# A change to a kernel

A Trainium2 kernel in Tile for eight cores. Each change is traced through the code before it is run; then its result is given, and at the end why.

## The inputs

From the reference program:

~~~python
D_MODEL = 1024
BATCH = 1
SEQ = 256
DEPTH = 2
CHUNK = 64
Q_BLOCK = 128
FOX_HEADS = 4
FOX_HEAD_DIM = 64
SB_HEADS = 4
SB_HEAD_DIM = 64
GDN_HEADS = 4
GDN_KEY_DIM = 128
GDN_VAL_DIM = 128
CONV_WIDTH = 4
FOX_W = FOX_HEADS * FOX_HEAD_DIM
SB_W = SB_HEADS * SB_HEAD_DIM
GDN_KW = GDN_HEADS * GDN_KEY_DIM
GDN_VW = GDN_HEADS * GDN_VAL_DIM
MIX_W = FOX_W + SB_W + GDN_VW
N_BRANCH = 3
FFN_HIDDEN = 2816
N_SUBLAYERS = 3
IN_SIZES = (FOX_W, FOX_W, FOX_W, FOX_HEADS,
            SB_W, SB_W, SB_W,
            2 * GDN_KW + GDN_VW, GDN_HEADS, GDN_HEADS,
            GDN_VW,
            N_BRANCH * D_MODEL)
IN_COLS = sum(IN_SIZES)
DEEPNORM_ALPHA = (2.0 * DEPTH) ** 0.25
DEEPNORM_BETA = (8.0 * DEPTH) ** -0.25
LN_EPS = 1e-5
RMS_EPS = 1e-6
kernel_name = 'hybrid_fox_sb_gdn_macaron_deepnorm'
_drawn_inputs = setup_float32
def setup_float32(seed: int = 0) -> dict:
    key = jax.random.key(0)
    ks = jax.random.split(key, 20)
    f32 = jnp.float32
    def nrm(k, shape, s):
        return jax.random.normal(k, shape, f32) * s
    x = nrm(ks[0], (BATCH, SEQ, D_MODEL), 1.0)
    c = nrm(ks[1], (BATCH, D_MODEL), 1.0)
    w_ada = nrm(ks[2], (DEPTH, D_MODEL, N_SUBLAYERS * 3 * D_MODEL), 0.2 * D_MODEL ** -0.5)
    b_ada = nrm(ks[3], (DEPTH, N_SUBLAYERS * 3 * D_MODEL), 0.02)
    ln_g = 1.0 + nrm(ks[4], (DEPTH, N_SUBLAYERS, D_MODEL), 0.02)
    ln_b = nrm(ks[5], (DEPTH, N_SUBLAYERS, D_MODEL), 0.02)
    ffn_w_up = nrm(ks[6], (DEPTH, 2, D_MODEL, 2 * FFN_HIDDEN), D_MODEL ** -0.5)
    ffn_w_down = nrm(ks[7], (DEPTH, 2, FFN_HIDDEN, D_MODEL), DEEPNORM_BETA * FFN_HIDDEN ** -0.5)
    w_in = nrm(ks[8], (DEPTH, D_MODEL, IN_COLS), D_MODEL ** -0.5)
    b_forget = jax.random.uniform(ks[9], (DEPTH, FOX_HEADS), f32, 1.0, 5.0)
    conv_w = nrm(ks[10], (DEPTH, CONV_WIDTH, 2 * GDN_KW + GDN_VW), CONV_WIDTH ** -0.5)
    gdn_a_log = jnp.log(jax.random.uniform(ks[11], (DEPTH, GDN_HEADS), f32, 1.0, 16.0))
    dt = jnp.exp(jax.random.uniform(ks[12], (DEPTH, GDN_HEADS), f32, math.log(1e-3), math.log(1e-1)))
    gdn_dt_bias = dt + jnp.log(-jnp.expm1(-dt))
    gdn_norm_g = 1.0 + nrm(ks[13], (DEPTH, GDN_VAL_DIM), 0.02)
    w_branch = jnp.concatenate([nrm(ks[14], (DEPTH, FOX_W, D_MODEL), FOX_W ** -0.5),
                                nrm(ks[15], (DEPTH, SB_W, D_MODEL), SB_W ** -0.5),
                                nrm(ks[16], (DEPTH, GDN_VW, D_MODEL), GDN_VW ** -0.5)], axis=1)
    w_o = nrm(ks[17], (DEPTH, D_MODEL, D_MODEL), DEEPNORM_BETA * D_MODEL ** -0.5)
    return {'x': x, 'c': c, 'w_ada': w_ada, 'b_ada': b_ada, 'ln_g': ln_g, 'ln_b': ln_b,
            'ffn_w_up': ffn_w_up, 'ffn_w_down': ffn_w_down, 'w_in': w_in, 'b_forget': b_forget,
            'conv_w': conv_w, 'gdn_a_log': gdn_a_log, 'gdn_dt_bias': gdn_dt_bias,
            'gdn_norm_g': gdn_norm_g, 'w_branch': w_branch, 'w_o': w_o}
def setup_float32(seed=0):
    import zlib
    import numpy as np
    out = dict(_drawn_inputs(seed))
    spreads = {}
    factors = {'b_ada': 3.203, 'gdn_norm_g': 8.0}
    for name, (base, spread) in spreads.items():
        noise = np.random.default_rng([zlib.crc32(name.encode()), seed]).standard_normal(out[name].shape)
        drawn = base * np.exp(spread * noise) if base else spread * noise
        out[name] = __import__('jax').numpy.asarray(drawn.astype(out[name].dtype))
    for name, factor in factors.items():
        out[name] = (out[name] * factor).astype(out[name].dtype)
    return out
def setup_inputs():
    return {k: jnp.asarray(v).astype(jnp.bfloat16) for k, v in setup_float32(0).items()}
~~~

## The kernel

This version passes the check below. Parts that the changes do not touch are left out, as marked.

~~~python
import numpy as np
import ml_dtypes
from concourse import mybir
import concourse.bass as bass
BF = mybir.dt.bfloat16
F32 = mybir.dt.float32
AF = mybir.ActivationFunctionType
OP = mybir.AluOpType
AX = mybir.AxisListType
GROUP = [list(range(8))]
ALL8 = ("core_a", "core_b", "hbm")
H4 = ("core_a", "core_b")
ALPHA = float((2.0 * 2) ** 0.25)
LN_EPS = 1e-5
RMS_EPS = 1e-6
# ... lines 16 to 28 left out
def _const_tables():
    i = np.arange(128)[:, None]
    j = np.arange(128)[None, :]
    ident = np.eye(128)
    ones = np.ones((128, 128))
# ... lines 34 to 37 left out
    cols = [ident, ones, m_it] + [m.T for m in levels]
    cb = np.concatenate(cols, axis=1).astype(ml_dtypes.bfloat16)
# ... lines 40 to 44 left out
    for v, (f, lb, g) in enumerate([(0, 0, -1), (0, 0, 1), (1, 0, 0), (0, -1, 0)]):
        sel[0, v], sel[32, v], sel[64, v] = f, lb, g
    sel[:, 7] = RMS_EPS
# ... lines 48 to 50 left out
    return cb, am, sel
def kernel(tc, ins, outs):
    nc = tc.nc
    PE, V, A, P, SP = nc.tensor, nc.vector, nc.scalar, nc.gpsimd, nc.sync
    out = outs[0]
    pid = nc.partition_id()
    head = pid // 2
    half = pid % 2
    cb_np, am_np, sel_np = _const_tables()
    cb_d = nc.inline_tensor(cb_np, name="cbtab")
    am_d = nc.inline_tensor(am_np, name="amtab")
# ... lines 62 to 70 stand in the diff
            for a in after:
                tc.add_manual_dep(p.ins, a.ins.name, nosync, reason="table order")
            return p
        def after_table(inst, p):
            nosync = mybir.DependencyInfo(mybir.DependencyClass.NoSync, mybir.DependencyReason.DATA)
            tc.add_manual_dep(inst.ins, p.ins.name, nosync, reason="table order")
# ... lines 77 to 82 left out
        cb = wt.tile([128, 10 * 128], BF, name="cb")
        am = wt.tile([128, 512], BF, name="am")
        selc = wt.tile([128, 16], F32, name="selc")
        scr = wt.tile([128, 2, 12], BF, name="scr")
        V.memset(vr[:], 0.0)
        SP.dma_start(out=cin[:], in_=ins["c"][0].rearrange("(p k) -> p k", p=128))
        wada_a = wt.tile([128, 8, 2, 128], BF, name="wada_a", tag="wada1", bufs=1)
        wada = [wt.tile([128, 8, n], BF, name=f"wada{q}", tag=f"wada{q // 2}", bufs=1) for q, n in enumerate((384, 512, 1152))]
        wsrc = [ins["w_ada"][l].rearrange("(p k) n -> p k n", p=128) for l in range(2)]
        for j in range(2):
            SP.dma_start(out=wada_a[:, :, j, :], in_=wsrc[0][:, :, bass.ds(pid * 128 + 1024 * j, 128)])
        A.dma_start(out=cb[:, 0:128], in_=cb_d[:, 0:128])
        A.dma_start(out=xs[:], in_=ins["x"][0].rearrange("(t p) d -> p t d", p=128))
        A.dma_start(out=br[:, 0, :], in_=ins["b_ada"][0].rearrange("(j n) -> j n", n=128))
        A.dma_start(out=selc[:], in_=sel_d[:, :])
# ... lines 98 to 101 left out
        def ld(out, in_):
            i = SP.dma_start(out=out, in_=in_)
            if ev[0] is not None:
                tc.add_manual_dep(i.ins, ev[0].ins.name, mybir.DependencyInfo(mybir.DependencyClass.Sync, mybir.DependencyReason.DATA), reason="load window")
# ... lines 106 to 203 left out
        ident = cb[:, 0:128]
        ones = cb[:, 128:256]
# ... lines 206 to 211 left out
        A.activation(out=sc[:], in_=cin[:], func=AF.Silu)
# ... lines 213 to 228 left out
        sca = {}
# ... lines 230 to 246 left out
        def ada_use(q):
# ... lines 248 to 253 left out
            V.tensor_tensor(out=mf[:, sl].rearrange("p (r j) -> p r j", r=8), in0=adar[q][:, :, 0:n], in1=bc[:, sl].rearrange("p (r j) -> p r j", r=8), op=OP.add)
            w0, nw = c0 // 8, n
            mo = wk.tile([128, n], F32, name=f"mo{q}")
            V.tensor_copy(mo[:].unsqueeze(2), mod[:, w0:w0 + n, bass.ds(pid, 1)])
            for w in range(w0, w0 + n):
                i = 3 * l + w // 3
                if i not in sca:
                    sca[i] = wk.tile([128, 3], F32, name=f"sca{i}")
                if w % 3 == 1:
                    V.scalar_tensor_tensor(out=sca[i][:, 0:1], in0=mo[:, w - w0:w - w0 + 1], scalar=1.0, in1=ln_g(i - 1), op0=OP.add, op1=OP.mult)
                elif w % 3 == 2:
                    V.tensor_scalar(out=sca[i][:, 2:3], in0=mo[:, w - w0:w - w0 + 1], scalar1=0.5 if i % 3 != 1 else 1.0, scalar2=0.5 if i % 3 != 1 else 1.0, op0=OP.mult, op1=OP.add)
            for s in subs:
                i = 3 * l + s
                st = absts[i]
                t = wk.tile([128, 8], F32, name=f"m1p{i}")
                P.tensor_scalar(out=t[:], in0=mod[:, 3 * s + 1, :], scalar1=1.0, scalar2=None, op0=OP.add)
                P.tensor_tensor(out=st[:, :, 0], in0=t[:], in1=lnc[:, 8 * i - 8:8 * i], op=OP.mult)
                P.tensor_tensor(out=t[:], in0=t[:], in1=lnc[:, 40 + 8 * i:48 + 8 * i], op=OP.mult)
                P.tensor_tensor(out=st[:, :, 32], in0=t[:], in1=mod[:, 3 * s, :], op=OP.add)
                abst[i] = st
        absts = {}
        for i in range(1, 6):
            absts[i] = wk.tile([128, 8, 33], BF, name=f"abst{i}")
            P.memset(absts[i][:], 0.0)
        def pick_scalars(l):
            rec = adar[0][:, :, 3:15].bitcast(BF)
            for q, row in enumerate((0, 32, 64)):
# ... lines 282 to 291 stand in the diff
                inc = cc.remote_dma_broadcast_einops(out_ap, in_ap, remote_sem=s, repeat=pattern)
                cc.wait_inc(s, inc, acquire=[out_ap])
        def all_to_all(out_ap, in_ap):
            with tc.collective(replica_groups=GROUP, shared_outs=[out_ap], sems=1) as cc:
                (s,) = cc.sems
                inc = cc.remote_dma_broadcast_einops(out_ap, in_ap, remote_sem=s, rearrange="R p S f -> S p R f")
                cc.wait_inc(s, inc, acquire=[out_ap])
        def awb_rows(i, w, base, ncols, name, add=None):
            t = rot.tile([33, ncols], BF, name=name, tag="awb" + str(ncols), bufs=1)
            st = abst[i]
            for c0 in range(0, ncols, 512):
                n = min(512, ncols - c0)
                ps = psum()
                for k in range(8):
                    PE.matmul(ps[0:33, 0:n], lhsT=st[:, k, :], rhs=w[:, k, base + c0:base + c0 + n], start=(k == 0), stop=(k == 7))
                if add is None:
                    A.copy(out=t[:, c0:c0 + n], in_=ps[0:33, 0:n])
                else:
                    V.tensor_tensor(out=t[:, c0:c0 + n], in0=ps[0:33, 0:n], in1=add, op=OP.add)
# ... lines 311 to 315 left out
        m0 = wk.tile([128, 2], F32, name="m0")
        V.tensor_tensor(out=m0[:], in0=pm0[:, 0:2], in1=bo[:], op=OP.add)
        V.tensor_scalar(out=m0[:, 1:2], in0=m0[:, 1:2], scalar1=1.0, scalar2=None, op0=OP.add)
# ... lines 319 to 321 left out
        ax = rot.tile([128, 256], F32, name="ax", tag="ax")
        A.mul(out=ax[:], in_=px[:, 0:256], mul=ALPHA)
        zb = rot.tile([128, 256], BF, name="za", tag="za")
        V.tensor_scalar(out=zb[:], in0=px[:, 0:256], scalar1=m0[:, 1:2], scalar2=m0[:, 0:1], op0=OP.mult, op1=OP.add)
        U = rot.tile([128, 8, 256], BF, name="U", tag="U")
        all_gather(U[:], zb[:], "R p f -> S p R f")
        lnexp, lastx = [None], [None]
        def norm_terms(i, strec):
            st = wk.tile([128, 12], F32, name=f"st{i}")
            V.tensor_reduce(out=st[:, 0:4], in_=strec[:].rearrange("p r f -> p f r"), axis=AX.X, op=OP.add)
            V.tensor_tensor(out=st[:, 8:10], in0=st[:, 0:2], in1=st[:, 0:2], op=OP.mult)
            V.tensor_tensor(out=st[:, 4:6], in0=st[:, 2:4], in1=st[:, 8:10], op=OP.subtract)
            V.tensor_scalar(out=st[:, 4:6], in0=st[:, 4:6], scalar1=LN_EPS, scalar2=None, op0=OP.max)
            after_table(A.activation(out=st[:, 10:12], in_=st[:, 4:6], func=AF.Ln), lnexp[0])
            lastx[0] = A.activation(out=st[:, 6:8], in_=st[:, 10:12], func=AF.Exp, scale=-0.5)
            if i < 6:
                dg = rot.tile([128, 2, 128], F32, name="dg", tag="dg", bufs=1)
                for t in range(2):
                    V.tensor_scalar(out=dg[:, t, :], in0=identf[:], scalar1=st[:, 6 + t:7 + t], scalar2=None, op0=OP.mult)
                pb = psum(tag="B")
                PE.matmul(pb[:, 0:256], lhsT=onesf[:], rhs=dg[:].rearrange("p t n -> p (t n)"), start=True, stop=True)
                rb = rot.tile([128, 256], F32, name="rb", tag="rb")
                A.copy(out=rb[:], in_=pb[:, 0:256])
            mst = msts[i % 2]
            V.tensor_copy(mst[:, :, 0], st[:, 0:2])
            V.tensor_tensor(out=mst[:, :, 32], in0=st[:, 4:6], in1=st[:, 6:8], op=OP.mult)
            pm = psum((128, 1024), BF, tag="B")
            for t in range(2):
                PE.transpose(pm[0:33, 128 * t:128 * t + 128], mst[:, t, :], ident)
            ms = rot.tile([33, 256], BF, name="ms", tag="ms")
            V.tensor_copy(ms[:], pm[0:33, 0:256])
            if i == 6:
                return st, ms, None
            return st, ms, rb
        def mean_bc(st):
            P.tensor_tensor(out=st[:, 8:10], in0=st[:, 0:2], in1=st[:, 6:8], op=OP.mult)
            dg = rot.tile([128, 2, 128], F32, name="dg2", tag="dg2", bufs=1)
            for t in range(2):
                P.tensor_scalar(out=dg[:, t, :], in0=identf[:], scalar1=st[:, 8 + t:9 + t], scalar2=None, op0=OP.mult)
            pb = psum()
            PE.matmul(pb[:, 0:256], lhsT=onesf[:], rhs=dg[:].rearrange("p t n -> p (t n)"), start=True, stop=True)
            return pb
        msts = []
        for q in range(2):
            t = wk.tile([128, 2, 33], BF, name=f"mst{q}")
            P.memset(t[:], 0.0)
            msts.append(t)
        identf = wk.tile([128, 128], F32, name="identf")
# ... lines 370 to 385 stand in the diff
                    inc = cc.remote_dma_broadcast_einops(rec[:], pay[:], remote_sem=cc.sems[0], rearrange="R p S f -> S p R f")
                    cc.wait_inc(cc.sems[0], inc, acquire=[rec[:]])
            else:
                dst = adar[ada_l]
                with tc.collective(replica_groups=GROUP, shared_outs=[rec[:], dst[:]], sems=2) as cc:
                    inc2 = cc.remote_dma_broadcast_einops(dst[:], adap[ada_l][:], remote_sem=cc.sems[1], repeat="R p f -> S p R f")
                    inc = cc.remote_dma_broadcast_einops(rec[:], pay[:], remote_sem=cc.sems[0], rearrange="R p S f -> S p R f")
                    cc.wait_inc(cc.sems[1], inc2, acquire=[dst[:]])
                    cc.wait_inc(cc.sems[0], inc, acquire=[rec[:]])
                ada_use(ada_l)
                if ada_l == 0:
                    pick_scalars(0)
            aw = rows_fn() if ada_l is None or ada_l == 1 else None
            ys = psum()
            for r in range(8):
                mm = PE.matmul(ys[:, 0:256], lhsT=ident, rhs=rec[:, r, :], start=(r == 0), stop=(r == 7))
            loads_after(("A2A", i), mm)
# ... lines 403 to 409 stand in the diff
            strec = rot.tile([128, 8, 4], F32, name="strec", tag="strec")
            z = rot.tile([128, 256], F32, name="z", tag="z")
# ... lines 412 to 424 stand in the diff
                cc.wait_inc(cc.sems[0], inc, acquire=[U[:]])
                cc.wait_inc(cc.sems[1], inc2, acquire=[strec[:]])
# ... lines 427 to 450 stand in the diff
                    ps = psum()
                    for k in range(8):
                        mm = PE.matmul(ps[0:sz, 0:256], lhsT=w[:, k, base + off:base + off + sz], rhs=U[:, k, :],
                                       start=(k == 0), stop=(k == 7 and awb is None))
# ... lines 455 to 476 stand in the diff
                        for ps, base in ((g, 0), (u, HID)):
                            PE.matmul(ps[0:sz_, 0:256], lhsT=awb[:, base + off_:base + off_ + sz_], rhs=ms[:], start=False, stop=True)
                    sg = rot.tile([128, 256], BF, name="sg", tag="sg")
                    h = rot.tile([128, 256], BF, name=f"h{off_}", tag=f"h{off_}")
                    if awb is None:
                        slast[0] = A.activation(out=sg[0:sz_], in_=g[0:sz_, 0:256], func=AF.Silu)
                        V.tensor_tensor(out=h[0:sz_], in0=u[0:sz_, 0:256], in1=sg[0:sz_], op=OP.mult)
                    else:
                        tg = rot.tile([128, 256], F32, name="tg", tag="tg")
                        tu = rot.tile([128, 256], BF, name="tu", tag="tu")
                        V.tensor_tensor(out=tg[0:sz_], in0=g[0:sz_, 0:256], in1=rb[0:sz_], op=OP.mult)
                        slast[0] = after_table(A.activation(out=sg[0:sz_], in_=tg[0:sz_], func=AF.Silu), pre_s)
                        V.tensor_tensor(out=tu[0:sz_], in0=u[0:sz_, 0:256], in1=rb[0:sz_], op=OP.mult)
                        V.tensor_tensor(out=h[0:sz_], in0=tu[0:sz_], in1=sg[0:sz_], op=OP.mult)
                    hs.append(h)
            wd = wdn[(l, f)]
            yp = [psum(tag="B") for _ in range(4)]
            for k, (off, sz) in enumerate(TILES):
                for j in range(8):
                    PE.matmul(yp[j // 2][:, 256 * (j % 2):256 * (j % 2) + 256], lhsT=wd[0:sz, k, 128 * j:128 * j + 128],
                              rhs=hs[k][0:sz], start=(k == 0 and j % 2 == 0), stop=(k == 2 and j % 2 == 1))
            if norm is not None:
                return yp, st, rb
            return yp
        def mixer_consts(l):
            ea = wk.tile([128, 1], F32, name=f"ea{l}")
            after_table(A.activation(out=ea[:], in_=alog_raw[:, l:l + 1], func=AF.Exp), lnexp[0])
            dgc = rot.tile([128, 12, 128], BF, name=f"dgc{l}", tag="dgc", bufs=1)
            for t in range(12):
                V.tensor_scalar(out=dgc[:, t, :], in0=ident, scalar1=vc[:, 12 * l + t:12 * l + t + 1], scalar2=None, op0=OP.mult)
            gx = wk.tile([128, 3, 260], BF, name=f"gx{l}")
            P.memset(gx[:, :, 0:3], 0.0)
            qz = wk.tile([128, 2, 128], BF, name=f"qz{l}")
            P.memset(qz[:], 0.0)
            vz = wk.tile([128, 2, 2, 128], BF, name=f"vz{l}")
            P.memset(vz[:], 0.0)
            return dict(ea=ea, dgc=dgc, gx=gx, qz=qz, vz=vz)
        def mixer(l, U, awb, aws, norm, c):
            w, ws = win[l], wsc[l]
            gx, qz, vz = c["gx"], c["qz"], c["vz"]
            s_g, s_ng, s_f, s_lb = (SEL[0:65, v, :] for v in range(4))
            hs = bass.ds(half * 128, 128)
            c0, c1 = slice(0, 128), slice(128, 256)
            def wtile(shape, dt, name):
                return rot.tile(shape, dt, name=name, tag="m_" + name, bufs=1)
            def v2(t):
                return t[:].rearrange("p (a n) -> p a n", a=2)
            def proj(col, ps, k0=0, k1=8):
                for k in range(k0, k1):
                    PE.matmul(ps[:, 0:256], lhsT=w[:, k, col:col + 128], rhs=U[:, k, :], start=(k == 0), stop=False)
                return ps
            def close(ps, aw, col):
                PE.matmul(ps[:, 0:256], lhsT=aw[:, col:col + 128], rhs=ms[:], start=False, stop=True)
            pr = psum()
            for k in range(8):
                mm = PE.matmul(pr[0:65, 0:256], lhsT=ws[:, k, :], rhs=U[:, k, :], start=(k == 0), stop=False)
# ... lines 533 to 547 stand in the diff
                for tap in range(4):
                    PE.matmul(pc[:, 0:256], lhsT=c["dgc"][:, 4 * cw + tap, :], rhs=gx[:, t, tap:tap + 256], start=(tap == 0), stop=(tap == 3))
                return pc
            def silu_parts(t, pc, eng):
                e = wtile([128, 256], F32, f"se{t}")
                s = wtile([128, 256], BF, f"sil{t}")
                A.activation(out=e[:], in_=pc[:, 0:256], func=AF.Exp, scale=-1.0)
                yield s
                eng.tensor_scalar(out=e[:], in0=e[:], scalar1=1.0e30, scalar2=None, op0=OP.min)
                yield s
                A.activation(out=e[:], in_=e[:], func=AF.Ln, bias=onesf[:, 0:1])
                yield s
                A.activation(out=e[:], in_=e[:], func=AF.Exp, scale=-1.0)
                yield s
# ... lines 562 to 629 stand in the diff
                (V if n < 2 else P).tensor_tensor(out=v2(ct), in0=v2(LT), in1=two(lmt(n)), op=OP.mult)
                cts.append(ct)
                if n == 0:
                    X1 = wtile([128, 256], BF, "xt1")
                    V.tensor_tensor(out=v2(X1), in0=v2(ct), in1=two(ident), op=OP.add)
            ge = wtile([128, 128], F32, "ge")
# ... lines 636 to 644 left out
            def fill_work():
                sg_q = silu_parts(1, pcq, P)
                qt = next(sg_q)
                pA = psum()
                for n_, awA in enumerate(awr_mm("awA", 384, 512, pA)):
                    if n_ < 2:
                        next(sg_q)
                    yield
                next(sg_q)
                pk2 = proj(384, psum(), 0, 4)
                yield
                A.copy(out=awA[:, 0:384], in_=pA[0:33, 0:384])
                proj(384, pk2, 4, 8)
                yield
                next(sg_q)
                A.copy(out=awA[:, 384:512], in_=pA[0:33, 384:512])
                close(pk2, awA, 0)
                pq2 = proj(512, psum(), 0, 4)
                yield
                pcv = conv(2)
                kT = wtile([128, 256], BF, "kT")
                V.tensor_tensor(out=kT[:], in0=pk2[:, 0:256], in1=rb, op=OP.mult)
                yield
                sg_v = silu_parts(2, pcv, P)
                vt = next(sg_v)
                proj(512, pq2, 4, 8)
                close(pq2, awA, 128)
                yield
                next(sg_v)
                V.scalar_tensor_tensor(out=qz[0:64, 0, :], in0=pq2[0:64, hs], scalar=0.125, in1=rb[0:64, hs], op0=OP.mult, op1=OP.mult)
                V.scalar_tensor_tensor(out=qz[64:128, 1, :], in0=pq2[64:128, hs], scalar=0.125, in1=rb[64:128, hs], op0=OP.mult, op1=OP.mult)
                sqq = wtile([128, 256], BF, "sqq")
                P.tensor_tensor(out=sqq[:], in0=qt[:], in1=qt[:], op=OP.mult)
                pvt = psum()
                for t in range(2):
                    for k in range(8):
                        PE.matmul(pvt[:, 128 * t:128 * t + 128], lhsT=U[:, k, 128 * t:128 * t + 128], rhs=w[:, k, 640:768], start=(k + t == 0), stop=False)
                    if t == 0:
                        yield
                        next(sg_v)
# ... lines 685 to 690 stand in the diff
                for R in RR:
                    PE.matmul(pS[:, 0:256], lhsT=s_f, rhs=R[:], start=False, stop=(R is Rl))
                pZ = psum()
                PE.matmul(pZ[:, 0:256], lhsT=qz[:, 1, :], rhs=kT[:], start=True, stop=True)
                yield
                next(sg_v)
                za = wtile([128, 256], F32, "zabs")
                A.activation(out=za[:], in_=pZ[:, 0:256], func=AF.Abs)
                kq = psum()
                for t in range(2):
                    s_ = slice(128 * t, 128 * t + 128)
                    PE.matmul(kq[:, s_], lhsT=kh[:, s_], rhs=qt[:, s_], start=(t == 0), stop=False)
# ... lines 703 to 717 stand in the diff
                yield
                A.activation(out=pf[:], in_=pS[:, 0:256], func=AF.Exp, bias=fm[:, 0:1], accum_out=fm[:, 1:2])
# ... lines 720 to 726 stand in the diff
                yield
                tm = wtile([128, 512], BF, "tm")
# ... lines 729 to 744 stand in the diff
                yield
                cs = wtile([128, 256], F32, "cs")
                V.tensor_tensor_scan(out=cs[:], data0=onesf[:, 0:1].broadcast_to([128, 256]), data1=smk[:], initial=0.0, op0=OP.mult, op1=OP.add)
                V.reciprocal(out=fm[:, 2:3], in_=fm[:, 1:2])
                dgr = wtile([128, 128], BF, "dgr")
                P.tensor_scalar(out=dgr[:], in0=ident, scalar1=fm[:, 2:3], scalar2=None, op0=OP.mult)
                next(awBg)
                yield
                gg = wtile([128, 128], F32, "gg")
                V.tensor_tensor(out=gg[:], in0=pgg[:, hs], in1=rb[:, hs], op=OP.mult)
                lb_ = wtile([128, 256], F32, "lb_")
                V.tensor_tensor(out=lb_[:], in0=pZ[:, 0:256], in1=spz[:], op=OP.subtract)
                next(awBg)
                yield
                V.tensor_tensor(out=lb_[:], in0=lb_[:], in1=cs[:], op=OP.add)
                V.tensor_scalar(out=fm[:, 3:4], in0=cs[:, 255:256], scalar1=-1.0, scalar2=None, op0=OP.mult)
                P.tensor_scalar(out=ge[:], in0=gg[:], scalar1=-80.0, scalar2=None, op0=OP.max)
                awB = next(awBg)
                yield
                wz = wtile([128, 256], BF, "wz")
                A.activation(out=wz[:], in_=lb_[:], func=AF.Exp, bias=fm[:, 3:4])
                A.activation(out=ge[:], in_=ge[:], func=AF.Exp, scale=-1.0)
# ... lines 767 to 769 left out
                pg0 = proj(896, psum(), 0, 3)
                yield
                V.tensor_tensor(out=wz[:], in0=wz[:], in1=am[:, 256:512], op=OP.mult)
                A.activation(out=ge[:], in_=ge[:], func=AF.Ln, bias=onesf[:, 0:1])
# ... lines 774 to 837 left out
            tm, qd, IT, eq = got["tm"], got["qd"], got["IT"], got["eq"]
# ... lines 839 to 848 left out
            pst = psum(tag="B")
# ... lines 850 to 892 left out
            ys = []
# ... lines 894 to 900 left out
            mc_ = wtile([128, 256], BF, "mc")
            mg = wtile([128, 256], BF, "mg")
            V.tensor_tensor(out=ma[:], in0=gts[0][:], in1=ys[0][:, 0:256], op=OP.mult)
            V.tensor_tensor(out=mb[:], in0=gts[1][:], in1=ys[1][:, 0:256], op=OP.mult)
            V.tensor_tensor(out=ma[:], in0=ma[:], in1=mb[:], op=OP.add)
            V.tensor_tensor(out=mc_[:], in0=gts[2][:], in1=ys[2][:, 0:256], op=OP.mult)
            V.tensor_tensor(out=mg[:], in0=ma[:], in1=mc_[:], op=OP.add)
            yp = [psum(tag="B") for _ in range(4)]
            for j in range(8):
                PE.matmul(yp[j // 2][:, 256 * (j % 2):256 * (j % 2) + 256], lhsT=wo[l][:, 128 * j:128 * j + 128], rhs=mg[:], start=(j % 2 == 0), stop=(j % 2 == 1))
            return yp, st, rbt
        def rows_of(i):
            if i == 6:
                return None, None
            l, s = divmod(i, 3)
            if s == 1:
                if l == 1:
                    pick_scalars(1)
                return awb_rows(i, win[l], 0, 384, f"awb{i}"), awb_rows(i, wsc[l], 0, 65, f"aws{i}", brow[:, l, :])
            return awb_rows(i, wup[(l, s // 2)], 0, 2 * HID, f"awb{i}"), None
        yp = ffn(0, 0, U, None, None)
# ... lines 922 to 924 left out
        bo0 = own(bc0, 9, "bo0")
        bcs = [bc0, to_cols(br[:, 1, :], 72, "bc1")]
        vc = to_cols(vr[:], 32, "vc")
        sca[0] = wk.tile([128, 3], F32, name="sca0")
        P.tensor_copy(brow[:], braw[:])
# ... lines 930 to 951 stand in the diff
            for hh in range(2):
                ps = psum()
                for r in range(4):
                    PE.matmul(ps[:, 128 * r:128 * r + 128], lhsT=U[:, 4 * hh + r, 128 * t:128 * t + 128], rhs=ident, start=(r == 0), stop=False)
                PE.matmul(ps[:], lhsT=ms[:, 128 * t:128 * t + 128], rhs=gbf[0:33, 512 * hh:512 * hh + 512], start=False, stop=True)
                if hh == 0:
                    A.activation(out=ot[:, t, 512 * hh:512 * hh + 512], in_=ps[:], func=AF.Copy, scale=st[:, 6 + t:7 + t])
                else:
                    V.tensor_scalar(out=ot[:, t, 512 * hh:512 * hh + 512], in0=ps[:], scalar1=st[:, 6 + t:7 + t], scalar2=None, op0=OP.mult)
            SP.dma_start(out=out[0].rearrange("(t p) d -> p t d", p=128)[:, t, :], in_=ot[:, t, :])
~~~

## The check

Each version is built for the chip and then run in the instruction-level simulator with its race detector on. The run must end, and the outputs must be finite and agree with the reference within bounds. A version can fail by a data race, a semaphore race, a deadlock, NaN or inf, wrong values, a read of memory that it has not written, or a refusal by the build. The simulator fills memory that was never written with NaN and refuses most reads of bytes that still belong to an earlier tile. Tile gives a tile its slot at its first write; tiles of one tag take their slots in the order in which the code first writes them, while other ready work may be reordered; a deadlock over slots is found when the kernel is built.

## Change 1, to the kernel above

~~~diff
--- before.py
+++ after.py
@@ -62,9 +62,13 @@
     sel_d = nc.inline_tensor(sel_np, name="seltab")
     with tc.sbuf_pool(name="wt", bufs=1) as wt, tc.sbuf_pool(name="wk", bufs=1) as wk, \
          tc.sbuf_pool(name="rot", bufs=2) as rot, tc.psum_pool(name="ps", bufs=4) as psp, \
-         tc.manual_schedule(engines={mybir.EngineType.SP}):
+         tc.manual_schedule(engines={mybir.EngineType.SP, mybir.EngineType.PE, mybir.EngineType.DVE, mybir.EngineType.Activation}):
         def psum(shape=(128, 512), dt=F32, tag="A"):
             return psp.tile(list(shape), dt, name="ps" + tag, tag=tag)
+        nosync = mybir.DependencyInfo(mybir.DependencyClass.NoSync, mybir.DependencyReason.DATA)
+        def order(later, earlier):
+            tc.add_manual_dep(later.ins, earlier.ins.name, nosync, reason="order")
+            return later
         def preload(name, after):
             p = A.preload_act_table_set(name)
             nosync = mybir.DependencyInfo(mybir.DependencyClass.NoSync, mybir.DependencyReason.DATA)
@@ -282,10 +286,12 @@
                 P.tensor_scalar(out=wsc[l][:, :, row:row + 1], in0=rec[:, :, bass.ds(head + 12 * l + 4 * q, 1)], scalar1=-1.0 if q < 2 else 1.0, scalar2=None, op0=OP.mult)
         def a_next(i):
             return sca[i + 1][:, 0:1] if i < 5 else ln_g(5)
-        def keep_busy(n):
+        def keep_busy(n, after):
             ps = psum()
             for k in range(n):
-                PE.matmul(ps[:, 0:256], lhsT=ident, rhs=cb[:, 0:256], start=(k == 0), stop=(k == n - 1))
+                m = PE.matmul(ps[:, 0:256], lhsT=ident, rhs=cb[:, 0:256], start=(k == 0), stop=(k == n - 1))
+                if k == 0:
+                    order(m, after)
         def all_gather(out_ap, in_ap, pattern):
             with tc.collective(replica_groups=GROUP, shared_outs=[out_ap], sems=1) as cc:
                 (s,) = cc.sems
@@ -370,16 +376,20 @@
         onesf = wk.tile([128, 128], F32, name="onesf")
         P.tensor_copy(identf[:], ident)
         P.memset(onesf[:], 1.0)
+        keep = wk.tile([128, 1], F32, name="keep")
+        P.memset(keep[:], 1.0)
+        P.memset(keep[32:33, :], 0.0)
         stc = wk.tile([128, 2], BF, name="stc")
         P.memset(stc[:, 0:1], -1.0 / 1024)
         P.memset(stc[:, 1:2], 1.0 / 1024)
-        def finish(i, yparts, ax, ada_l, rows_fn, _u):
+        def finish(i, yparts, ax_fn, ada_l, rows_fn, _u):
             pay = rot.tile([128, 8, 256], BF, name="pay", tag="pay", bufs=1)
             for q in range(4):
                 A.copy(out=pay[:, 2 * q, :], in_=yparts[q][:, 0:256])
                 V.tensor_copy(pay[:, 2 * q + 1, :], yparts[q][:, 256:512])
             if i % 3 != 1:
                 lnexp[0] = preload("natural_log_exp_and_others", [slast[0]])
+            ax = ax_fn()
             rec = rot.tile([128, 8, 256], BF, name="rec", tag="rec", bufs=1)
             if ada_l is None:
                 with tc.collective(replica_groups=GROUP, shared_outs=[rec[:]], sems=1) as cc:
@@ -403,7 +413,7 @@
             s2a = wk.tile([128, 1], F32, name=f"s2a{i}")
             V.tensor_tensor(out=s2a[:], in0=sca[i][:, 2:3], in1=a_next(i), op=OP.mult)
             axa = rot.tile([128, 256], F32, name="axa", tag="axa")
-            P.tensor_scalar(out=axa[:], in0=ax[:], scalar1=a_next(i), scalar2=None, op0=OP.mult)
+            V.tensor_scalar(out=axa[:], in0=ax[:], scalar1=a_next(i), scalar2=None, op0=OP.mult)
             za = rot.tile([128, 256], BF, name="za", tag="za")
             V.scalar_tensor_tensor(out=za[:], in0=ys[:, 0:256], scalar=s2a[:], in1=axa[:], op0=OP.mult, op1=OP.add)
             U = rot.tile([128, 8, 256], BF, name="U", tag="U")
@@ -412,13 +422,15 @@
             zb = rot.tile([128, 2, 256], BF, name="zb", tag="zb")
             sp = rot.tile([128, 4], F32, name="stpay", tag="stpay")
             V.scalar_tensor_tensor(out=zb[:, 0, :], in0=ys[:, 0:256], scalar=sca[i][:, 2:3], in1=ax[:], op0=OP.mult, op1=OP.add)
-            V.tensor_tensor(out=zb[:, 1, :], in0=zb[:, 0, :], in1=zb[:, 0, :], op=OP.mult)
+            sqi = V.tensor_tensor(out=zb[:, 1, :], in0=zb[:, 0, :], in1=zb[:, 0, :], op=OP.mult)
             pst = psum()
             for a in range(2):
                 for t in range(2):
-                    PE.matmul(pst[:, 2 * a + t:2 * a + t + 1], lhsT=zb[:, a, 128 * t:128 * t + 128], rhs=stc[:, a:a + 1], start=(a + t == 0), stop=(a + t == 2))
+                    mm2 = PE.matmul(pst[:, 2 * a + t:2 * a + t + 1], lhsT=zb[:, a, 128 * t:128 * t + 128], rhs=stc[:, a:a + 1], start=(a + t == 0), stop=(a + t == 2))
+                    last_st = mm2
+            zi = V.scalar_tensor_tensor(out=z[:], in0=ys[:, 0:256], scalar=sca[i][:, 2:3], in1=ax[:], op0=OP.mult, op1=OP.add)
+            order(zi, sqi)
             V.tensor_tensor(out=sp[:], in0=pst[:, 0:4], in1=selc[:, 10:14], op=OP.add)
-            V.scalar_tensor_tensor(out=z[:], in0=ys[:, 0:256], scalar=sca[i][:, 2:3], in1=ax[:], op0=OP.mult, op1=OP.add)
             with tc.collective(replica_groups=GROUP, shared_outs=[U[:], strec[:]], sems=2) as cc:
                 inc = cc.remote_dma_broadcast_einops(U[:], za[:], remote_sem=cc.sems[0], repeat="R p f -> S p R f")
                 inc2 = cc.remote_dma_broadcast_einops(strec[:], sp[:], remote_sem=cc.sems[1], repeat="R p f -> S p R f")
@@ -427,24 +439,24 @@
             if aw is None:
                 aw = rows_fn()
             else:
-                keep_busy(12)
+                keep_busy(12, last_st)
             return U, strec, z, aw
         def next_ax(i, z, rb, st):
-            nb = mean_bc(st)
             t = rot.tile([128, 256], F32, name="axt", tag="axt")
             P.tensor_tensor(out=t[:], in0=z[:], in1=rb[:], op=OP.mult)
+            nb = mean_bc(st)
             V.tensor_tensor(out=t[:], in0=t[:], in1=nb[:, 0:256], op=OP.add)
             gb = wk.tile([128, 2], F32, name=f"gb{i}")
             P.tensor_scalar(out=gb[:, 0:1], in0=ln_g(i), scalar1=ALPHA, scalar2=None, op0=OP.mult)
             P.tensor_scalar(out=gb[:, 1:2], in0=ln_b(i), scalar1=ALPHA, scalar2=None, op0=OP.mult)
             n = rot.tile([128, 256], F32, name="ax", tag="ax")
-            P.tensor_scalar(out=n[:], in0=t[:], scalar1=gb[:, 0:1], scalar2=gb[:, 1:2], op0=OP.mult, op1=OP.add)
+            V.tensor_scalar(out=n[:], in0=t[:], scalar1=gb[:, 0:1], scalar2=gb[:, 1:2], op0=OP.mult, op1=OP.add)
             return n
         TILES = ((0, 128), (128, 128), (256, 96))
         slast = [None]
         def ffn(l, f, U, awb, norm):
             w = wup[(l, f)]
-            hs = []
+            hs, P0 = [], None
             for n, (off, sz) in enumerate(TILES):
                 pre = []
                 for base in (0, HID):
@@ -455,22 +467,13 @@
                         if k == 0 and n == 0 and base == 0:
                             loads_after(("U", 3 * l + f * 2), mm)
                     pre.append(ps)
-                if n == 0:
-                    P0 = pre
-                    if norm is None:
-                        pre_s = None
-                        todo = ((0, P0),)
-                    else:
-                        todo = ()
-                elif n == 1:
-                    if norm is not None:
-                        st, ms, rb = norm()
-                        pre_s = preload("silu_and_others", [lastx[0]])
-                        todo = ((0, P0), (1, pre))
-                    else:
-                        todo = ((1, pre),)
-                else:
-                    todo = ((2, pre),)
+                if n == 0 and norm is not None:
+                    st, ms, rb = norm()
+                    pre_s = preload("silu_and_others", [lastx[0]])
+                if norm is None:
+                    pre_s = None
+                P0 = pre if n == 0 else P0
+                todo = ((n, pre),) if norm is None else ((), ((0, P0), (1, pre)), ((2, pre),))[n]
                 for m, (g, u) in todo:
                     off_, sz_ = TILES[m]
                     if awb is not None:
@@ -533,15 +536,19 @@
                 if k == 0:
                     loads_after(("U", 3 * l + 1), mm)
             pkk = proj(0, psum())
-            pqq = proj(128, psum())
             st, ms, rbt = norm()
             rb = rbt[:]
+            pqq = proj(128, psum())
             PE.matmul(pr[0:65, 0:256], lhsT=aws[:, :], rhs=ms[:], start=False, stop=True)
             close(pkk, awb, 0)
             close(pqq, awb, 128)
-            y = wtile([65, 256], F32, "y")
+            ya = wtile([65, 256], F32, "ya")
+            yr = wtile([65, 256], F32, "yr")
+            V.tensor_tensor(out=yr[:], in0=pr[0:65, 0:256], in1=rb[0:65], op=OP.mult)
+            V.scalar_tensor_tensor(out=ya[:], in0=yr[:], scalar=-1.0, in1=yr[:], op0=OP.mult, op1=OP.min)
             V.tensor_tensor(out=gx[:, 0, 3:259], in0=pkk[:, 0:256], in1=rb, op=OP.mult)
-            V.tensor_tensor(out=y[:], in0=pr[0:65, 0:256], in1=rb[0:65], op=OP.mult)
+            A.activation(out=ya[:], in_=ya[:], func=AF.Exp)
+            A.activation(out=ya[:], in_=ya[:], func=AF.Ln, bias=onesf[0:65, 0:1])
             def conv(t):
                 pc = psum(tag="B")
                 cw = (1, 0, 2)[t]
@@ -562,68 +569,62 @@
                 V.tensor_tensor(out=s[:], in0=pc[:, 0:256], in1=e[:], op=OP.mult)
                 yield s
             pc = conv(0)
-            ya = wtile([65, 256], F32, "ya")
-            A.activation(out=ya[:], in_=y[:], func=AF.Abs)
             pvv = proj(256, psum())
             close(pvv, awb, 256)
             sk = silu_parts(0, pc, V)
             ktl = next(sk)
-            A.activation(out=ya[:], in_=ya[:], func=AF.Exp, scale=-1.0)
+            V.scalar_tensor_tensor(out=yr[:], in0=yr[:], scalar=0.0, in1=ya[:], op0=OP.max, op1=OP.add)
             next(sk)
             next(sk)
-            A.activation(out=ya[:], in_=ya[:], func=AF.Ln, bias=onesf[0:65, 0:1])
             next(sk)
-            V.tensor_tensor(out=gx[:, 1, 3:259], in0=pqq[:, 0:256], in1=rb, op=OP.mult)
-            pcq = conv(1)
-            next(sk)
-            sq = wtile([128, 256], BF, "sqk")
-            V.tensor_tensor(out=sq[:], in0=ktl[:], in1=ktl[:], op=OP.mult)
-            pss = psum(tag="B")
-            PE.matmul(pss[:, 0:256], lhsT=ones, rhs=sq[:], start=True, stop=True)
-            spl = wtile([65, 256], F32, "spl")
-            V.scalar_tensor_tensor(out=spl[:], in0=y[:], scalar=0.0, in1=ya[:], op0=OP.max, op1=OP.add)
             cum = wtile([65, 256], F32, "cum")
-            V.tensor_tensor_scan(out=cum[:], data0=onesf[0:65, 0:1].broadcast_to([65, 256]), data1=spl[:], initial=0.0, op0=OP.mult, op1=OP.add)
-            V.tensor_copy(cum[32:33, :], spl[32:33, :])
-            rk = wtile([128, 256], F32, "rk")
-            A.activation(out=rk[:], in_=pss[:, 0:256], func=AF.Ln, bias=selc[:, 7:8])
-            A.activation(out=rk[:], in_=rk[:], func=AF.Exp, scale=-0.5)
+            V.tensor_tensor_scan(out=cum[:], data0=keep[0:65, 0:1].broadcast_to([65, 256]), data1=yr[:], initial=0.0, op0=OP.mult, op1=OP.add)
             Rh = wtile([65, 256], BF, "Rh")
             Rl = wtile([65, 256], BF, "Rl")
             ea = c["ea"][0:65]
             V.tensor_scalar(out=Rh[:], in0=cum[:], scalar1=ea, scalar2=None, op0=OP.mult)
             V.scalar_tensor_tensor(out=Rl[:], in0=cum[:], scalar=ea, in1=Rh[:], op0=OP.mult, op1=OP.subtract)
-            kh = wtile([128, 256], BF, "kh")
-            V.tensor_tensor(out=kh[:], in0=ktl[:], in1=rk[:], op=OP.mult)
+            next(sk)
+            sq = wtile([128, 256], BF, "sqk")
+            V.tensor_tensor(out=sq[:], in0=ktl[:], in1=ktl[:], op=OP.mult)
+            V.tensor_tensor(out=gx[:, 1, 3:259], in0=pqq[:, 0:256], in1=rb, op=OP.mult)
             RR = (Rh, Rl)
             aI = psum(tag="B")
             PE.matmul(aI[:, 0:256].rearrange("p (a n) -> p a n", a=2), lhsT=ident, rhs=two(m_it), start=True, stop=False)
+            aB = psum(tag="B")
+            for q, R in enumerate(RR):
+                PE.matmul(aB[:, 0:256], lhsT=s_lb, rhs=R[:], start=(q == 0), stop=(q == 1))
+            pss = psum(tag="B")
+            PE.matmul(pss[:, 0:256], lhsT=ones, rhs=sq[:], start=True, stop=True)
+            rk = wtile([128, 256], F32, "rk")
+            EB = wtile([128, 256], BF, "EB")
+            A.activation(out=EB[:], in_=aB[:, 0:256], func=AF.Exp)
+            A.activation(out=rk[:], in_=pss[:, 0:256], func=AF.Ln, bias=selc[:, 7:8])
+            A.activation(out=rk[:], in_=rk[:], func=AF.Exp, scale=-0.5)
             for R in RR:
                 PE.matmul(aI[:, 0:256], lhsT=s_g, rhs=R[:], start=False, stop=False)
-            for t in range(2):
-                for q, R in enumerate(RR):
-                    PE.matmul(aI[:, 128 * t:128 * t + 128], lhsT=R[:, 128 * t:128 * t + 128], rhs=s_ng, start=False, stop=(t == 1 and q == 1))
-            aB = psum(tag="B")
+                for t in range(2):
+                    PE.matmul(aI[:, 128 * t:128 * t + 128], lhsT=R[:, 128 * t:128 * t + 128], rhs=s_ng, start=False, stop=False)
             for q, R in enumerate(RR):
                 end = R[:, 127:128].broadcast_to([65, 128])
-                PE.matmul(aB[:, 0:256], lhsT=s_lb, rhs=R[:], start=(q == 0), stop=False)
-                PE.matmul(aB[:, 256:384], lhsT=s_g, rhs=R[:, 128:256], start=False, stop=False)
-                PE.matmul(aB[:, 256:384], lhsT=s_ng, rhs=end, start=False, stop=False)
-                PE.matmul(aB[:, 384:512], lhsT=s_ng, rhs=R[:, 0:128], start=False, stop=False)
-                PE.matmul(aB[:, 384:512], lhsT=s_g, rhs=end, start=False, stop=(q == 1))
-            EB = wtile([128, 512], BF, "EB")
-            EI = wtile([128, 256], BF, "EI")
-            A.activation(out=EB[:], in_=aB[:], func=AF.Exp)
-            A.activation(out=EI[:], in_=aI[:, 0:256], func=AF.Exp)
+                PE.matmul(aI[:, 256:384], lhsT=s_g, rhs=R[:, 128:256], start=False, stop=False)
+                PE.matmul(aI[:, 256:384], lhsT=s_ng, rhs=end, start=False, stop=False)
+                PE.matmul(aI[:, 384:512], lhsT=s_ng, rhs=R[:, 0:128], start=False, stop=False)
+                PE.matmul(aI[:, 384:512], lhsT=s_g, rhs=end, start=False, stop=(q == 1))
+            kh = wtile([128, 256], BF, "kh")
+            V.tensor_tensor(out=kh[:], in0=ktl[:], in1=rk[:], op=OP.mult)
             kb = wtile([128, 256], BF, "kb")
-            V.tensor_tensor(out=kb[:], in0=kh[:], in1=EB[:, 0:256], op=OP.mult)
+            V.tensor_tensor(out=kb[:], in0=kh[:], in1=EB[:], op=OP.mult)
+            EI = wtile([128, 512], BF, "EI")
+            A.activation(out=EI[:], in_=aI[:], func=AF.Exp)
             kk = psum(tag="B")
             for t in range(2):
                 s_ = slice(128 * t, 128 * t + 128)
                 PE.matmul(kk[:, s_], lhsT=kh[:, s_], rhs=kb[:, s_], start=(t == 0), stop=(t == 1))
+            pcq = conv(1)
             V.tensor_tensor(out=gx[:, 2, 3:259], in0=pvv[:, 0:256], in1=rb, op=OP.mult)
             LT = wtile([128, 256], BF, "LT")
-            V.scalar_tensor_tensor(out=LT[:], in0=kk[:, 0:256], scalar=-1.0, in1=EI[:], op0=OP.mult, op1=OP.mult)
+            V.scalar_tensor_tensor(out=LT[:], in0=kk[:, 0:256], scalar=-1.0, in1=EI[:, 0:256], op0=OP.mult, op1=OP.mult)
             cts = []
             for n in range(7):
                 ct = wtile([128, 256], BF, f"ct{n}")
@@ -685,6 +686,9 @@
                     PE.matmul(pvt[:, 128 * t:128 * t + 128], lhsT=ms[:, 128 * t:128 * t + 128], rhs=awA[:, 256:384], start=False, stop=(t == 1))
                 yield
                 next(sg_v)
+                for t in range(2):
+                    for a in range(2):
+                        A.activation(out=vz[:, t, a, 64 * a:64 * a + 64], in_=pvt[:, 128 * t + 64 * a:128 * t + 64 * a + 64], func=AF.Copy, scale=st[:, 6 + t:7 + t])
                 pS = psum()
                 PE.matmul(pS[:, 0:256], lhsT=qz[:, 0, :], rhs=kT[:], start=True, stop=False)
                 PE.matmul(pS[:, 0:256], lhsT=ident, rhs=am[:, 0:256], start=False, stop=False)
@@ -703,15 +707,19 @@
                 PE.matmul(kq[:, 256:512], lhsT=ones, rhs=sqq[:], start=False, stop=True)
                 yield
                 A.activation(out=za[:], in_=za[:], func=AF.Exp, scale=-1.0)
+                IT = wtile([128, 256], BF, "IT")
+                V.tensor_tensor(out=IT[:], in0=kq[:, 0:256], in1=EI[:, 0:256], op=OP.mult)
+                eq = wtile([128, 128], F32, "eq")
+                V.tensor_scalar(out=eq[:], in0=kq[:, bass.ds(half * 128 + 256, 128)], scalar1=RMS_EPS, scalar2=128 * RMS_EPS, op0=OP.add, op1=OP.mult)
                 fm = wtile([128, 4], F32, "fm")
                 V.tensor_reduce(out=fm[:, 0:1], in_=pS[:, 0:256], axis=AX.X, op=OP.max, negate=True)
                 dT = wtile([128, 512], BF, "dT")
-                P.tensor_tensor(out=dT[:, 256:384], in0=kb[:, 128:256], in1=EB[:, 256:384], op=OP.mult)
-                P.tensor_tensor(out=dT[:, 384:512], in0=kh[:, 0:128], in1=EB[:, 384:512], op=OP.mult)
+                P.tensor_tensor(out=dT[:, 256:384], in0=kb[:, 128:256], in1=EI[:, 256:384], op=OP.mult)
+                P.tensor_tensor(out=dT[:, 384:512], in0=kh[:, 0:128], in1=EI[:, 384:512], op=OP.mult)
                 pgg = proj(768, psum(), 0, 4)
                 yield
                 A.activation(out=za[:], in_=za[:], func=AF.Ln, bias=onesf[:, 0:1])
-                P.tensor_tensor(out=dT[:, 0:256], in0=vt[:], in1=EB[:, 0:256], op=OP.mult)
+                P.tensor_tensor(out=dT[:, 0:256], in0=vt[:], in1=EB[:], op=OP.mult)
                 pf = wtile([128, 256], BF, "pf")
                 proj(768, pgg, 4, 8)
                 close(pgg, awA, 384)
@@ -720,7 +728,7 @@
                 spz = wtile([128, 256], F32, "spz")
                 V.scalar_tensor_tensor(out=spz[:], in0=pZ[:, 0:256], scalar=0.0, in1=za[:], op0=OP.max, op1=OP.add)
                 qd = wtile([128, 128], BF, "qd")
-                P.tensor_tensor(out=qd[:], in0=qt[:, 128:256], in1=EB[:, 256:384], op=OP.mult)
+                P.tensor_tensor(out=qd[:], in0=qt[:, 128:256], in1=EI[:, 256:384], op=OP.mult)
                 ptm = psum((128, 1024), BF)
                 for t in (2, 3, 0, 1):
                     PE.transpose(ptm[:, 128 * t:128 * t + 128], dT[:, 128 * t:128 * t + 128], ident)
@@ -729,16 +737,9 @@
                 V.tensor_copy(tm[:], ptm[:, 0:512])
                 smk = wtile([128, 256], F32, "smk")
                 V.tensor_tensor(out=smk[:], in0=spz[:], in1=am[:, 256:512], op=OP.mult)
-                IT = wtile([128, 256], BF, "IT")
                 got.update(tm=tm, qd=qd, IT=IT)
                 yield
-                V.tensor_tensor(out=IT[:], in0=kq[:, 0:256], in1=EI[:], op=OP.mult)
-                eq = wtile([128, 128], F32, "eq")
-                V.tensor_scalar(out=eq[:], in0=kq[:, bass.ds(half * 128 + 256, 128)], scalar1=RMS_EPS, scalar2=128 * RMS_EPS, op0=OP.add, op1=OP.mult)
                 got["eq"] = eq
-                for t in range(2):
-                    for a in range(2):
-                        A.activation(out=vz[:, t, a, 64 * a:64 * a + 64], in_=pvt[:, 128 * t + 64 * a:128 * t + 64 * a + 64], func=AF.Copy, scale=st[:, 6 + t:7 + t])
                 pB = psum()
                 awBg = awr_mm("awB", 896, 384, pB)
                 next(awBg)
@@ -930,22 +931,21 @@
         P.tensor_scalar(out=brow[:, :, 0:1], in0=brow[:, :, 0:1], scalar1=-1.0, scalar2=None, op0=OP.mult)
         SEL = wk.tile([128, 4, 128], BF, name="SEL")
         P.tensor_copy(SEL[:], selc[:, 0:4].unsqueeze(2).broadcast_to([128, 4, 128]))
-        U, strec, z, aw = finish(0, yp, ax, 0, lambda: rows_of(1), None)
+        U, strec, z, aw = finish(0, yp, lambda: ax, 0, lambda: rows_of(1), None)
         mc = {0: mixer_consts(0)}
         for i in range(1, 6):
             l, s = divmod(i, 3)
             awb, aws = aw
             if s == 1:
-                yp, st, rb = mixer(l, U, awb, aws, lambda: norm_terms(i, strec), mc[l])
-                ax = next_ax(i - 1, z, rb, st)
+                if True:
+                    yp, st, rb = mixer(l, U, awb, aws, lambda: norm_terms(i, strec), mc[l])
             else:
                 yp, st, rb = ffn(l, s // 2, U, awb, lambda: norm_terms(i, strec))
-                ax = next_ax(i - 1, z, rb, st)
             if i in (1, 2):
                 ada_cols(i)
+            U, strec, z, aw = finish(i, yp, lambda: next_ax(i - 1, z, rb, st), i if i in (1, 2) else None, lambda: rows_of(i + 1), None)
             if i == 2:
                 mc[1] = mixer_consts(1)
-            U, strec, z, aw = finish(i, yp, ax, i if i in (1, 2) else None, lambda: rows_of(i + 1), None)
         st, ms, _ = norm_terms(6, strec)
         ot = rot.tile([128, 2, 1024], BF, name="ot", tag="pay", bufs=1)
         for t in range(2):
~~~

### Trace

1. The hunks in order.
   - `manual_schedule` gains PE, DVE and Activation; `order` adds a NoSync edge.
   - `keep_busy` takes `after`.
   - New `keep` [128,1]; `finish` takes `ax_fn` and calls it after the `pay` copies.
   - `axa` moves from P to V; `z` is written before `sp`, behind `sqi`.
   - `next_ax` reorders `mean_bc`, and `ax` moves to V.
   - `ffn` calls `norm` after tile 0.
   - The mixer's softplus is rebuilt on `ya`/`yr`; the scan uses `keep`.
   - `EB` shrinks to 256 columns, `EI` grows to 512, the PSUM tiles `aB`/`aI` likewise; `conv(1)` moves behind `kk`.
   - `fill_work` moves the `vz` copies, `IT` and `eq` earlier.
   - `mixer_consts(1)` and `next_ax` move in the outer loop.

2. Three engines now run in code order, so a PSUM slot whose reader stands later than its next writer, behind an instruction that itself waits on that writer, would close a cycle. Tag A has 4 slots and tag B has 4, each one 2 KiB bank. In `ffn` with a norm, tile 0 takes A1 and A2; `norm_terms` takes `pb` and `pm` from B; tile 1 takes A3 and A4. Does tile 2 then find a slot? Its `pre` is written after `todo = ((0, P0), (1, pre))` has been emitted, whose reads `in0=g[...]` and `in0=u[...]` release all four. For `norm is None`, `todo` is `((n, pre),)` on each trip. `pre_s` is set at n=0 and first read at n=1. The four `yp` in B come after `pb` is copied into `rb` and `pm` into `ms`. No cycle here.

3. Mixer, tag A: `pr`, `pkk`, `pqq`, `pvv` fill the four. Their readers are `yr`, `gx[:, 0]`, `gx[:, 1]` and `gx[:, 2]`, all emitted before `fill_work`'s `pA` is written. Tag B: `pb`, `pm`, `pc`, `aI`, `aB`, `pss`, `kk`, `pcq`. `aB` needs a free slot: `pb` was read by the copy to `rb`. `pss` takes the one from `pm`, read by the copy to `ms`. `kk` can take the one from `pc`, whose last reader is the fifth `next(sk)`. The count is one at `ktl = next(sk)`, three in a row, then one before `sq`: five steps, matching Exp, min, Ln, Exp, multiply. `pcq` comes after the activation of `EI`, the last reader of `aI`. Every release is earlier in the printed order.

4. Inside `fill_work`, tag A in write order is, up to `pB`, `pA`, `pk2`, `pq2`, `pvt`, `pS`, `pZ`, `kq`, `pgg`, `ptm`, `pB`. Would `pgg` be a fifth live tile? With the `vz` copies in their old place `pvt`, `pS`, `pZ`, `kq`, `pgg` would be five. The change puts `A.activation(out=vz[...], in_=pvt[...])` before `pS`, and `IT` and `eq`, the readers of `kq`, before `pgg = proj(768, psum(), 0, 4)`. Live at `pgg` are `pS`, `pZ` and itself, with two released slots behind. `ptm` follows `pf`, the last read of `pS`. At `pB` the live ones are `pZ`, `pgg` and itself, since `tm` has read `ptm`. The slots fit.

5. Are the values of the gates kept? `ya` = min(-yr, yr) = -|yr|, then Exp, then Ln with bias 1, and `yr` = max(yr, 0) + ya: softplus, as before with Abs and scale -1. The scan computes state = keep·state + yr. `keep` is 1.0 everywhere, then `P.memset(keep[32:33, :], 0.0)`, so row 32 carries yr itself; the old code copied `spl[32:33]` there. Rows 0 and 64 accumulate. The two memsets overlap on one tile, which Tile orders. No left-out name is needed for that.

6. Accumulation in `aI`: the first matmul writes columns 0:256 with `start=True`. The Trainium skill's PSUM page says such a matmul clears the written bits of the whole 2 KiB bank in the quadrants written, so the first writes to 256:384 and 384:512 with `start=False` overwrite, and the later ones add. No second `start=True` falls in the bank. Columns 0:128 receive the mask, two `s_g` terms and two `s_ng` terms, as before; 256:384 receives `s_g` on R[128:256] and `s_ng` on `end`, for both R. `aB` gets start at q=0 and stop at q=1. The readers follow the move: `dT[:, 256:384]`, `dT[:, 384:512]` and `qd` take `EI[:, 256:384]` or `EI[:, 384:512]`, and `kb` and `dT[:, 0:256]` take `EB[:]`. `LT` and `IT` take `EI[:, 0:256]`.

7. Order of first reads. `conv(1)` reads `gx[:, 1]`, written by V before `pss`. `pcq` goes to `silu_parts(1, pcq, P)` afterwards. `qt` is finished at the fifth `next(sg_q)`, before `sqq`. `vt` gets its last step before `za`, and `dT[:, 0:256]` reads it later. `kq` needs `sqq`, written by P earlier. `got["eq"]` names the tile made above it.

8. Activation tables now follow code order. Does any Exp run under the silu set? `finish(2)` preloads the Ln/Exp set since 2 % 3 is not 1, and `mixer_consts(1)` with its Exp now follows that call; its old place was after the Silu of `ffn`. `finish(1)` needs no preload because the mixer uses Ln and Exp. `pre_s` stands after `lastx[0]` and before the Silu. This question resolves in favour of the change.

9. Closures: `lambda: next_ax(i - 1, z, rb, st)` is called inside `finish(i)`, before `U, strec, z, aw` are reassigned, so `z` is the previous one. For i=0 the lambda returns the first `ax`, and the loop no longer rebinds it. `z` and `rb` are in tags of two slots; the new `z` is written after the old was read. `last_st` is defined before `keep_busy(12, last_st)`, and its edge points backwards in PE's order, as does that of `order(zi, sqi)` in DVE's.

10. Could P, still scheduled freely, wait against V? The `next_ax` chain is P, PE, V; it needs `z`, `rb` and `st`, all complete. The sends of `pay` read only the copies emitted before, so they do not need the result of this chain. V is legal for `ax` and `axa`, SBUF fp32 operands with [P,1] scalars.

11. Space: `y`, `ya`, `spl` at 1 KiB each become `ya` and `yr`; `EB` loses 512 bytes and `EI` gains 512; `keep` is small. The total falls.

12. Remaining exposure: `ada_cols`, the triangular solve and the tail of the mixer are left out, and their slot use in fixed order cannot be checked. `ada_cols` runs while four `yp` hold tag B; a B tile there would cycle, but its lines are not printed.

13. Weighing: no printed line shows a fault. The riskiest access is the write of `pgg` and `ptm` into reused A slots under fixed order, closed by the `vz`, `IT` and `eq` reads now standing earlier. The forecast is a pass, with a slot deadlock as the main residual.

Verdict before the run: it passes the check (chance of passing: 75 in 100).

### Result

The version passed the check.

## Why change 1 passed

A near version deadlocked:

~~~text
concourse.bass_interp.DeadlockException: Deadlock detected!
Tile psAL713_932 (needed by I-933, InstMatmult from kernel.py::530) is waiting for a slot of tag 'A' of pool 'ps' (bufs=4); all of that tag's slots are held by psAL680_835, psAL690_884, psAL695_889, psAL701_914.
If the tiles on a line above must be live at the same time, raise bufs= for their tag or give some of them another tag.
Core 0, ins I-934, InstMatmult from kernel.py::530 deadlocked waiting for instruction I-933, InstMatmult from kernel.py::530 to start in instruction I-934
[cut]
~~~

From that version to this one (the hunks that bear on the fault; 3 others are left out):

~~~diff
--- before.py
+++ after.py
@@ -688,4 +687,7 @@
                 yield
                 next(sg_v)
+                for t in range(2):
+                    for a in range(2):
+                        A.activation(out=vz[:, t, a, 64 * a:64 * a + 64], in_=pvt[:, 128 * t + 64 * a:128 * t + 64 * a + 64], func=AF.Copy, scale=st[:, 6 + t:7 + t])
                 pS = psum()
                 PE.matmul(pS[:, 0:256], lhsT=qz[:, 0, :], rhs=kT[:], start=True, stop=False)
@@ -706,4 +708,8 @@
                 yield
                 A.activation(out=za[:], in_=za[:], func=AF.Exp, scale=-1.0)
+                IT = wtile([128, 256], BF, "IT")
+                V.tensor_tensor(out=IT[:], in0=kq[:, 0:256], in1=EI[:, 0:256], op=OP.mult)
+                eq = wtile([128, 128], F32, "eq")
+                V.tensor_scalar(out=eq[:], in0=kq[:, bass.ds(half * 128 + 256, 128)], scalar1=RMS_EPS, scalar2=128 * RMS_EPS, op0=OP.add, op1=OP.mult)
                 fm = wtile([128, 4], F32, "fm")
                 V.tensor_reduce(out=fm[:, 0:1], in_=pS[:, 0:256], axis=AX.X, op=OP.max, negate=True)
@@ -732,14 +738,7 @@
                 smk = wtile([128, 256], F32, "smk")
                 V.tensor_tensor(out=smk[:], in0=spz[:], in1=am[:, 256:512], op=OP.mult)
-                IT = wtile([128, 256], BF, "IT")
                 got.update(tm=tm, qd=qd, IT=IT)
                 yield
-                V.tensor_tensor(out=IT[:], in0=kq[:, 0:256], in1=EI[:, 0:256], op=OP.mult)
-                eq = wtile([128, 128], F32, "eq")
-                V.tensor_scalar(out=eq[:], in0=kq[:, bass.ds(half * 128 + 256, 128)], scalar1=RMS_EPS, scalar2=128 * RMS_EPS, op0=OP.add, op1=OP.mult)
                 got["eq"] = eq
-                for t in range(2):
-                    for a in range(2):
-                        A.activation(out=vz[:, t, a, 64 * a:64 * a + 64], in_=pvt[:, 128 * t + 64 * a:128 * t + 64 * a + 64], func=AF.Copy, scale=st[:, 6 + t:7 + t])
                 pB = psum()
                 awBg = awr_mm("awB", 896, 384, pB)
~~~

In the near version the tightest place is tag `A` of the PSUM pool (4 slots) at `pgg = proj(768, psum(), 0, 4)`. The rule comes from the code and the message: under `manual_schedule`, PE, DVE and Activation issue in code order, and a tile waits until a slot's last reader is done.

In the near version the message gives the four holders. Counted along the printed lines they are `pvt`, `pS`, `pZ` and `kq`, and the waiter is `pgg`, a fifth tile, written by `proj`'s matmul. The reads of `kq` (`IT`, `eq`) stood behind `V.tensor_copy(tm[:], ptm[:, 0:512])` on DVE. That copy needs `ptm`'s transposes, which stand on PE behind `pgg`'s matmuls, so the slot of `kq` cannot be released before `pgg` has one. `lb_`, the last reader of `pZ`, is also behind that copy. The `vz` copies, the readers of `pvt`, stood there too, behind `pf` on Activation. Which instruction holds back `pf` and `vz` is not named; it is likely work that runs between the yields, whose lines are left out.

The passing version reads `pvt` into `vz` before `pS` is made, and `kq` into `IT` and `eq` before `pgg`. Two slots are then released, so `pgg` takes one and `ptm` has another. Either move alone was not run.

On a chip. No chip run of this version is shown, and a pass in the simulator leaves that open.

The trace in hindsight. The forecast was right. Step 4 decided it: it listed `pvt`, `pS`, `pZ`, `kq`, `pgg` as five for four slots and named the lines that release two, which the near run's message matches tile by tile.

The five live tiles of step 4 need `IT` and `eq` in their old place as well as the `vz` copies.

Step 12 rested on left-out lines: whether `ada_cols` or the mixer's tail takes a slot too many. The pass settles that, since a slot cycle is found at build. Steps 3 and 4 also passed over the work between `fill_work`'s yields, which is not printed. The pass further settles, for the simulator, the gate rewrite with `keep` in step 5 and the single `start=True` of `aI` in step 6.

To carry over. When engines are put into fixed code order, list the live PSUM tiles of a tag at each new first write, and check that enough last reads stand earlier in the code than that write, not behind an instruction that itself waits on it.
